# A change to a kernel

A Trainium2 kernel in Tile. Each change is traced through the code before it is run; then its result is given, and at the end why.

## The inputs

From the reference program:

~~~python
D_MODEL = 1024
BATCH = 1
SEQ = 256
DEPTH = 2
PLE_DIM = 256
N_HEADS = 16
HEAD_DIM = 64
ATT_DIM = N_HEADS * HEAD_DIM
NSA_KV_HEADS = 4
NSA_KV_DIM = NSA_KV_HEADS * HEAD_DIM
CMP_BLOCK = 32
CMP_STRIDE = 16
CMP_HIDDEN = 256
SEL_BLOCK = 64
SEL_TOPN = 16
WINDOW = 512
NSA_Q_BLOCK = 64
NSA_PROJ = ATT_DIM + 6 * NSA_KV_DIM + 3 * N_HEADS
MOBA_KV_HEADS = 4
MOBA_KV_DIM = MOBA_KV_HEADS * HEAD_DIM
MOBA_BLOCK = 256
MOBA_TOPK = 3
MOBA_Q_BLOCK = 16
N_GROUPS = 4
EXPERTS_PER_GROUP = 8
N_EXPERTS = N_GROUPS * EXPERTS_PER_GROUP
TOPK_IN_GROUP = 2
D_EXPERT = 128
NORM_EPS = 1e-6
FORCED_SCORE = 1e9
DEPTH_2 = 1
D_MIX = D_MODEL
D_POOL = D_MIX // 2
D_ATTN = D_MIX - D_POOL
POOL_WINDOWS = (2, 4, 8, 16)
N_POOL_GROUPS = len(POOL_WINDOWS)
POOL_GROUP_DIM = D_POOL // N_POOL_GROUPS
N_HEADS_2 = D_ATTN // HEAD_DIM
DILATION_PAIRS = ((128, 1), (512, 4), (2048, 16))
Q_BLOCK = 128
D_PROJ_IN = D_POOL + 3 * D_ATTN
D_FF = 2816
N_MOD = 9
EPS = 1e-6
_drawn_inputs = setup_inputs
def setup_inputs(seed=0):
    out = dict(first_inputs(seed))
    for name, value in second_inputs(seed + 1).items():
        if name != "x":
            out[name + "_2"] = value
    return out
def setup_inputs(seed=0):
    import zlib
    import numpy as np
    out = dict(_drawn_inputs(seed))
    spreads = {}
    factors = {'ln_ple': 2.721,
     'a_ck_pos': 4.009,
     'k_norm_shared': 3.111,
     'b_q_norm': 2.934,
     'moe_b_expert': 3.181,
     'b_ada_2': 4.014,
     'g_ffn1_2': 8.0,
     'g_mix_2': 6.733,
     'pool_scale_2': 8.0,
     'g_ffn2_2': 8.0}
    for name, (base, spread) in spreads.items():
        noise = np.random.default_rng([zlib.crc32(name.encode()), seed]).standard_normal(out[name].shape)
        drawn = base * np.exp(spread * noise) if base else spread * noise
        out[name] = jnp.asarray(drawn.astype(out[name].dtype))
    for name, factor in factors.items():
        out[name] = (out[name] * factor).astype(out[name].dtype)
    return out
~~~

## The kernel

This version passes the check below. Parts that the changes do not touch are left out, as marked.

~~~python
from contextlib import ExitStack
import numpy as np
import concourse.bass as bass
import concourse.tile as tile
from concourse import mybir
F32 = mybir.dt.float32
F32R = mybir.dt.float32r
BF16 = mybir.dt.bfloat16
I32 = mybir.dt.int32
AF = mybir.ActivationFunctionType
OP = mybir.AluOpType
AX = mybir.AxisListType
P = 128
T = 256
D = 1024
KT = 8
# ... lines 17 to 21 left out
class Packed:
    def __init__(self):
        self.at, self.n, self.parts = {}, 0, []
    def add(self, name, a):
        a = np.ascontiguousarray(a, dtype=np.float32).reshape(P, -1)
        self.at[name] = (self.n, a.shape[1])
        self.n += a.shape[1]
        self.parts.append(a)
    def array(self):
        return np.ascontiguousarray(np.concatenate(self.parts, axis=1))
# ... lines 32 to 38 stand in the diff
    n = np.arange(32)[None]
    t = np.arange(T).reshape(2, P)
    d_c = t[:, :, None] - (16 * n[None] + 31)
    d_c = np.where((d_c >= 0) & (n[None] < 15), -d_c, -BIG)
    c.add("dist_c", d_c.transpose(1, 0, 2))
    c.add("valid", (t >= 31).astype(np.float32).T)
# ... lines 45 to 51 stand in the diff
    half = (np.arange(P) // 64)[:, None]
    inv = (np.float64(0.125) / slopes).astype(np.float32)
    c.add("qsc", inv[2 * np.arange(8)[None] + half])
    slopes2 = (2.0 ** (-np.arange(1.0, 9.0))).astype(np.float32)
    inv2 = (0.125 / slopes2).astype(np.float32)
    c.add("qsc2", inv2[2 * np.arange(4)[None] + half])
    mult = ((dist <= 128).astype(np.float32) + (dist % 4 == 0) + (dist % 16 == 0)) * (dist >= 0)
    m.add("dist2", np.where(mult > 0, -dist, -BIG))
    m.add("mult", mult)
    t0 = np.arange(T)
    band = np.zeros((T, 4, T), np.float32)
    for g, w in enumerate((2, 4, 8, 16)):
# ... lines 64 to 66 left out
    m.add("tri", (q < np.arange(P)[None]).astype(np.float32))
    m.add("band", np.concatenate([band[:P].reshape(P, -1), band[P:, :, P:].reshape(P, -1)], axis=1))
    return c, m, slopes, slopes2
def columns(v):
    return np.asarray(v, np.float32).reshape(KT, P).T
def moving_units(w, widths, step=4):
    out, n0 = [], 0
    for width in widths:
        for k0 in range(0, w.shape[0] // P, step):
            b = w[k0 * P:(k0 + step) * P, n0:n0 + width].reshape(-1, P, width)
            out.append(np.ascontiguousarray(b.transpose(1, 0, 2)).ravel())
        n0 += width
    return np.concatenate(out)
def ffn_units(wg, wu, wd):
# ... lines 81 to 87 left out
def lay_out(inp):
    a = {k: np.asarray(v) for k, v in inp.items()}
    c, m, _, _ = shape_constants()
# ... lines 91 to 114 left out
    cols = np.r_[1024:2304, 2560:2608, 2304:2560, 0:1024]
    gu = np.stack([a["moe_w_gate"], a["moe_w_up"]], axis=2).reshape(16, 4, 2, 4, 2, P, P)
# ... lines 117 to 119 left out
    arrays = {
        "x": a["x"][0], "consts": c.array(), "mixc": m.array(), "small": s.array(), "rows": rows, "bias": bias,
        "w_a_in": moving_units(np.ascontiguousarray(w_in[:, cols]), Z_WIDTHS),
        "w_cmp": np.concatenate([moving_units(a[n][0], [256], 8) for n in ("a_ck_w1", "a_cv_w1")]),
# ... lines 124 to 127 left out
        "moe_gu": np.ascontiguousarray(gu), "moe_dn": np.ascontiguousarray(dn),
        "w_gate": np.concatenate([moving_units(a["ple_w_gate"][i], [512, 512]) for i in range(2)]),
        "w_proj": np.concatenate([moving_units(a["ple_w_proj"][i], [D], 2) for i in range(2)]),
# ... lines 131 to 135 left out
        "w_m_out": moving_units(a["w_out_2"][0], [512, 512]),
        "pT": np.ascontiguousarray(a["p"][:, 0].transpose(0, 2, 1)).reshape(2, 2, P, T),
        "b_ada": np.ascontiguousarray(a["b_ada_2"][0]),
    }
    return arrays, c.at, m.at, s.at
class Block:
    def __init__(self, ctx, tc, A, out, c_at, m_at, s_at, dbg=None):
        self.tc, self.nc, self.A, self.out = tc, tc.nc, A, out
        self.c_at, self.m_at, self.s_at, self.dbg = c_at, m_at, s_at, dbg or {}
# ... lines 145 to 151 stand in the diff
        self.wk = pool("work", 2)
        self.st = pool("stat", 2)
        self.pa = pool("pa", 4, space=bass.MemoryType.PSUM)
        self.pb = pool("pb", 4, space=bass.MemoryType.PSUM)
        self.dram = pool("dram", 2, space=bass.MemoryType.DRAM)
        self.flip = 0
    def dump(self, name, ap):
        if name in self.dbg:
            self.nc.gpsimd.dma_start(self.dbg[name], ap)
    def e(self, shape, dtype=F32):
        t = self.ep.tile(shape, dtype, tag="e", name="e")
        return t
    def w4(self, shape, dtype=F32):
        t = self.w4p.tile(shape, dtype, tag="w4", name="w4")
        return t
    def stat(self, shape, tag, dtype=F32, bufs=None):
        t = self.st.tile(shape, dtype, tag=tag, name=tag, bufs=bufs)
        return t
    def psa(self, shape):
        t = self.pa.tile(shape, F32, tag="a", name="a")
        return t
    def psb(self, shape):
        t = self.pb.tile(shape, F32, tag="b", name="b")
        return t
    def c(self, name, lo=0, hi=None):
        o, n = self.c_at[name]
        return self.consts[:, o + lo:o + (n if hi is None else hi)]
    def s(self, name, lo=0, hi=None):
        o, n = self.s_at[name]
        return self.small[:, o + lo:o + (n if hi is None else hi)]
    def copy(self, out, in_, scale=None):
        self.flip ^= 1
        if scale is not None and self.flip:
            self.nc.scalar.activation(out, in_, AF.Identity, scale=scale)
        elif scale is not None:
            self.nc.vector.tensor_scalar(out, in_, scale, None, op0=OP.mult)
        elif self.flip:
            self.nc.scalar.activation(out, in_, AF.Copy)
        else:
            self.nc.vector.tensor_copy(out, in_)
    def unit(self, name, off, n):
        src = self.A[name]
        r = self.raw.tile([P, 2048], F32, tag="raw", name="raw")
        self.nc.sync.dma_start(r[:, :n], bass.AP(tensor=src.tensor, offset=src.offset + off, ap=[[n, P], [1, n]]))
        return r
    def halves(self, raw, n, k):
        nc = self.nc
        m = n // 2
        for i in range(2):
            hi = self.split_p.tile([P, 1024], F32R, tag="hi", name="hi")
            lo = self.split_p.tile([P, 1024], F32R, tag="lo", name="lo")
# ... lines 203 to 206 left out
    def parts(self, hi, lo, src):
        self.nc.scalar.activation(hi, src, AF.Copy)
        self.nc.vector.tensor_tensor(lo, src, hi, op=OP.subtract)
# ... lines 210 to 223 left out
        for _ in range(3):
# ... lines 225 to 227 left out
    def rstd(self):
        nc = self.nc
        ss = self.stat([P, 2, 2], "ss")
        for half in range(2):
            for t in range(2):
                junk = self.w4([P, 512])
                nc.scalar.activation(junk, self.h[:, t, half * 512:(half + 1) * 512], AF.Square,
                                     accum_out=ss[:, t, half:half + 1])
# ... lines 236 to 242 left out
        ps = self.psb([P, 2, T])
# ... lines 244 to 248 left out
    def gained_T(self, gains):
        nc = self.nc
        outs = [(self.e([P, KT, T], F32R), self.e([P, KT, T], F32R)) for _ in gains]
        for k in range(KT // 2):
            ps = self.transposed(self.h, k)
            for g, (hi, lo) in zip(gains, outs):
                for j in range(2):
                    kk = 2 * k + j
# ... lines 257 to 260 left out
    def modulated_T(self, gain, shift, fill):
# ... lines 262 to 264 left out
        hi, lo = self.e([P, KT, T], F32R), self.e([P, KT, T], F32R)
        ps = [self.transposed(self.h, k) for k in range(2)]
# ... lines 267 to 269 left out
        rb = self.wk.tile([P, T], F32, tag="xn", name="rbc", bufs=4)
        nc.vector.tensor_copy(rb, pr)
        for k in range(KT // 2):
            if k >= 2:
                ps.append(self.transposed(self.h, k))
            for j in range(2):
                kk = 2 * k + j
                f = self.wk.tile([P, T], F32, tag="xn", name="xn", bufs=4)
# ... lines 278 to 281 left out
    def dense(self, x, name, widths, put, off=0, K=KT):
        for ci, w in enumerate(widths):
            ps = [self.psa([P, 512]) for _ in range(2)]
            for u in range(K // 4):
                raw = self.unit(name, off, 4 * w)
                off += 4 * P * w
                for k0, hi, lo in self.halves(raw, 4 * w, 4):
                    for kk in range(2):
                        k = 4 * u + k0 + kk
                        for t in range(2):
                            sl = slice(t * P, (t + 1) * P)
# ... lines 293 to 297 left out
    def dense_T(self, x, name, n, put, off):
        ps = [self.psb([P, 2, T]) for _ in range(2)]
        for u in range(2):
            raw = self.unit(name, off, 4 * n * P)
            off += 4 * P * n * P
            for k0, hi, lo in self.halves(raw, 4 * n * P, 4):
                for f in range(n):
                    for kk in range(2):
                        k = 4 * u + k0 + kk
                        sl = slice(f * P, (f + 1) * P)
# ... lines 308 to 312 left out
    def add_h(self, ci, t, ps):
        sl = slice(ci * 512, ci * 512 + 512)
# ... lines 315 to 328 left out
        self.nc.vector.tensor_scalar(qg, sc, gain, None, op0=OP.mult)
# ... lines 330 to 345 left out
    def k_T(self, br, k, gain):
# ... lines 347 to 349 left out
        kd = self.w4([P, 2, 4, 2, 64])
        for t in range(2):
            for hf in range(2):
                nc.vector.tensor_tensor(kd[:, t, :, hf], heads[t], r[:, 4 * t:4 * t + 4, None].to_broadcast([P, 4, 64]),
                                        op=OP.mult)
        kdf = kd.rearrange("p t g h d -> p t (g h d)")
        for i in range(2):
            self.put_k(4 * br + 2 * i, self.transposed(kdf, i), gain)
    def put_k(self, idx, ps, gain):
        nc = self.nc
        for hf, eng in ((0, "s"), (1, "v")):
            sl = slice(64 * hf, 64 * hf + 64)
            dst = self.KB[idx // 4][sl, idx % 4:idx % 4 + 2, hf, :]
            if gain is None:
                self.copy(dst, ps[sl])
            elif eng == "s":
                nc.scalar.activation(dst, ps[sl], AF.Identity, scale=gain[sl])
            else:
                nc.vector.tensor_scalar(dst, ps[sl], gain[sl], None, op0=OP.mult)
    def softmax_T(self, j, kb, QT, slopes, dist, mult, gate):
        nc = self.nc
        s0 = self.psa([P, 2, P])
        nc.tensor.matmul(s0, QT[:, j, 0:P], kb[:, :, 0:P], start=True, stop=True)
        s1 = self.psa([P, 2, T])
        nc.tensor.matmul(s1, QT[:, j, P:T], kb, start=True, stop=True)
# ... lines 375 to 382 stand in the diff
        den = self.stat([P, 4], "den")
        for i, (p, s, a, b) in enumerate(blocks):
            if mult is None:
                nc.scalar.activation(p, p, AF.Exp, bias=m[:, i:i + 1], scale=-1.0, accum_out=den[:, i:i + 1])
            else:
                nc.scalar.activation(p, p, AF.Exp, bias=m[:, i:i + 1], scale=-1.0)
                nc.vector.tensor_tensor_reduce(out=p, in0=p, in1=mult[:, a:b], scale=1.0, scalar=0.0,
                                               op0=OP.mult, op1=OP.add, accum_out=den[:, i:i + 1])
        w = self.stat([P, 4], "w")
        nc.vector.tensor_scalar(den, den, 1e-30, None, op0=OP.max)
        nc.vector.reciprocal(w, den)
        if gate is not None:
            nc.vector.tensor_tensor(w.rearrange("p (t h) -> p t h", t=2), w.rearrange("p (t h) -> p t h", t=2),
                                    gate, op=OP.mult)
        for i, (p, s, a, b) in enumerate(blocks):
            nc.vector.tensor_scalar(p, p, w[:, i:i + 1], None, op0=OP.mult)
        pT = self.pp_p.tile([P, 2, 3 * P], F32, tag="pT", name="pT")
        for hh in range(2):
            ps = self.psb([P, 3 * P])
            nc.tensor.transpose(ps[:, 0:P], p0[:, hh], self.ident)
            nc.tensor.transpose(ps[:, P:2 * P], p1[:, hh, 0:P], self.ident)
            nc.tensor.transpose(ps[:, 2 * P:], p1[:, hh, P:T], self.ident)
            nc.scalar.activation(pT[:, hh], ps, AF.Copy)
        return pT
    def attend(self, oT, pT, v, start, stop):
        mm = self.nc.tensor.matmul
        for hh in range(2):
            mm(oT[64 * hh:64 * hh + 64, :], v(0, hh), pT[:, hh, 0:T], start=start, stop=False)
        for hh in range(2):
            mm(oT[64 * hh:64 * hh + 64, P:T], v(1, hh), pT[:, hh, T:], start=False, stop=stop)
    def compress(self, two):
# ... lines 414 to 417 left out
        for i in range(2):
# ... lines 419 to 434 left out
            for u in range(2):
                raw = self.unit("w_cmp", (2 * i + u) * P * 2048, 2048)
# ... lines 437 to 440 left out
        x2 = self.wk.tile([P, T], F32, tag="xn", name="x2", bufs=4)
# ... lines 442 to 444 left out
        nc.scalar.activation(x2, x2, AF.Tanh, scale=float(np.sqrt(2.0 / np.pi)))
        nc.vector.scalar_tensor_tensor(x2, x2, 1.0, hid, op0=OP.add, op1=OP.mult)
        ps = self.psb([P, 2, P])
# ... lines 448 to 453 left out
        for f in range(2):
            nc.scalar.activation(hk[:, f, :, 0:16], ps[:, f, 0:64].rearrange("p (g n) -> p g n", g=4), AF.Copy,
                                 scale=0.5)
# ... lines 457 to 463 left out
        pv = self.psb([P, 4, 64])
# ... lines 465 to 471 left out
        nc.scalar.activation(junk, pk, AF.Square, accum_out=ss)
# ... lines 473 to 475 left out
        kd = self.wk.tile([P, 2, 64], F32, tag="xn", name="kd", bufs=4)
        for hf in range(2):
            nc.vector.tensor_scalar(kd[:, hf], pk, r, None, op0=OP.mult)
        ps = self.psb([P, 4, 32])
        nc.tensor.transpose(ps.rearrange("p g n -> p (g n)"), kd.rearrange("p h d -> p (h d)"), self.ident)
        for hf in range(2):
            sl = slice(64 * hf, 64 * hf + 64)
            nc.vector.tensor_scalar(self.KC[sl, :, hf], ps[sl], self.s("a_k_norm0")[sl], None, op0=OP.mult)
    def compressed_softmax(self, c, QT, gates, PC):
        nc = self.nc
        pT = self.psb([P, 2, T])
        full = [P, 8, 32]
# ... lines 488 to 492 left out
            p = self.wk.tile(full, F32, tag="xn", name="pc", bufs=4)
# ... lines 494 to 511 left out
    def nsa(self):
# ... lines 513 to 543 left out
        QT = self.e([P, 8, T])
        PC = self.e([P, 4, T])
        aT = None
        def pair(j):
            g = j // 2
            oT = self.psb([P, T])
            for br in range(2):
                pT = self.softmax_T(j, self.KB[br][:, g], QT, self.slopes, self.c("dist"), None,
# ... lines 552 to 571 left out
    def moba(self):
# ... lines 573 to 583 left out
        QT = self.e([P, 8, T])
        off = 0
        for c in range(2):
            q = self.w4([P, 2, 512])
            off = self.dense(xq, "w_b_q", [512], lambda ci, t, ps: self.copy(q[:, t], ps, r[:, t:t + 1]), off)
            self.q_T(QT, c, q, qg)
        aT = (self.e([P, KT, T], F32R), self.e([P, KT, T], F32R))
        for j in range(8):
            g = j // 2
            oT = self.psb([P, T])
            pT = self.softmax_T(j, self.KB[0][:, g], QT, self.slopes, self.c("dist"), None, None)
            self.attend(oT, pT, lambda t, hh: V[:, t, 64 * g:64 * g + 64], True, True)
            self.parts(aT[0][:, j], aT[1][:, j], oT)
            self.fill("moba", j)
            if j == 6:
                self.pp = self.project(1)
        self.dense(aT, "w_b_out", [512, 512], self.add_h)
    def route(self, i, xT, r):
        nc = self.nc
        if i == 0:
            self.tri = self.cp.tile([P, P], BF16, name="tri")
            tri = self.wk.tile([P, P], F32, tag="xn", name="tri_f", bufs=4)
            o, n = self.m_at["tri"]
            nc.gpsimd.dma_start(tri, self.A["mixc"][:, o:o + n])
            nc.vector.tensor_copy(self.tri, tri)
            self.eoff = self.cp.tile([P, 32], BF16, name="eoff")
            nc.vector.tensor_copy(self.eoff, self.c("eoff"))
        bias = self.wk.tile([P, 36], F32, tag="rb", name="rb", bufs=1)
# ... lines 612 to 626 stand in the diff
        gm = self.stat([P, 2], "gm", bufs=1)
        nc.vector.tensor_reduce(gm, lg, axis=AX.X, op=OP.max)
        eq = self.stat([P, 2, 4], "geq", bufs=1)
        nc.vector.tensor_tensor(eq, lg, gm[:, :, None].to_broadcast([P, 2, 4]), op=OP.is_equal)
        nc.vector.tensor_tensor(eq, eq, self.c("rev4")[:, None, :].to_broadcast([P, 2, 4]), op=OP.mult)
        gf = self.stat([P, 2], "gf", bufs=1)
        nc.vector.tensor_reduce(gf, eq, axis=AX.X, op=OP.max)
        nc.vector.tensor_tensor(eq, eq, gf[:, :, None].to_broadcast([P, 2, 4]), op=OP.not_equal)
        le = self.stat([P, 2, 4, 8], "le", bufs=1)
        nc.vector.scalar_tensor_tensor(le, eq[:, :, :, None].to_broadcast([P, 2, 4, 8]), -3e38,
                                       L[:, :, 4:36].rearrange("p t (g e) -> p t g e", g=4), op0=OP.mult, op1=OP.add)
        top = self.stat([P, 2, 8], "top", bufs=1)
        ix = self.stat([P, 2, 8], "ix", mybir.dt.uint32, bufs=1)
        for t in range(2):
            lt = le[:, t].rearrange("p g e -> p (g e)")
            nc.vector.max(top[:, t], lt)
            nc.vector.max_index(ix[:, t], top[:, t], lt)
# ... lines 644 to 646 left out
        nc.vector.tensor_tensor(OH, self.c("iota", 0, 32)[:, None, None, :].to_broadcast([P, 2, 2, 32]),
                                fx[:, :, :, None].to_broadcast([P, 2, 2, 32]), op=OP.is_equal)
        Mb = self.stat([P, 2, 32], "Mb", BF16, bufs=1)
        nc.vector.tensor_tensor(Mb, OH[:, :, 0], OH[:, :, 1], op=OP.add)
        pr = self.psb([P, 2, 32])
        for t in range(2):
            nc.tensor.matmul(pr[:, t], self.ones_b, self.eoff, start=True, stop=False)
            if t:
                nc.tensor.matmul(pr[:, 1], self.ones_b, Mb[:, 0], start=False, stop=False)
# ... lines 656 to 658 left out
        slot = self.stat([P, 2, 2], "slot", bufs=1)
        nc.vector.tensor_reduce(slot, tmp, axis=AX.X, op=OP.add)
        over = self.stat([P, 2, 2], "over", bufs=1)
        nc.vector.scalar_tensor_tensor(over, fx, -float(CAP), slot, op0=OP.mult, op1=OP.add)
        nc.vector.tensor_scalar(over, over, CAP - 0.5, None, op0=OP.is_ge)
        nc.vector.scalar_tensor_tensor(slot, over, 1e6, slot, op0=OP.mult, op1=OP.add)
        return OH, Mb, slot, over, L, gm, top
    def route_rest(self, i, Mb, L, gm, top):
        nc = self.nc
        eg = self.stat([P, 2, 4], "eg", bufs=1)
        nc.vector.tensor_tensor(eg, L[:, :, 0:4], gm[:, :, None].to_broadcast([P, 2, 4]), op=OP.subtract)
        nc.scalar.activation(eg, eg, AF.Exp)
        gw = self.stat([P, 2], "gw", bufs=1)
        nc.vector.tensor_reduce(gw, eg, axis=AX.X, op=OP.add)
        w = self.cp.tile([P, 2, 2], F32, name=f"moe_w{i}")
        ex = self.stat([P, 2], "ex", bufs=1)
        nc.vector.tensor_tensor(ex, top[:, :, 1], top[:, :, 0], op=OP.subtract)
        nc.scalar.activation(ex, ex, AF.Exp)
        den = self.stat([P, 2], "dn", bufs=1)
        nc.vector.scalar_tensor_tensor(den, ex, 1.0, gw, op0=OP.add, op1=OP.mult)
        nc.vector.reciprocal(w[:, :, 0], den)
        nc.vector.tensor_tensor(w[:, :, 1], w[:, :, 0], ex, op=OP.mult)
        pc = self.psb([P, 32])
        for t in range(2):
            nc.tensor.matmul(pc, self.ones_b, Mb[:, t], start=(t == 0), stop=(t == 1))
        full = self.stat([P, 32], "full", bufs=1)
        nc.vector.tensor_scalar(full, pc, CAP + 0.5, None, op0=OP.is_ge)
        n_full = self.stat([P, 1], "nfull", bufs=1)
        nc.vector.tensor_reduce(n_full, full, axis=AX.X, op=OP.add)
        n_full_i = self.stat([P, 1], "nfulli", I32, bufs=1)
# ... lines 689 to 706 stand in the diff
            ps = self.transposed(self.h, k)
# ... lines 708 to 798 stand in the diff
        nc = self.nc
        one = self.stat([P, 32], "one", bufs=1)
        f = self.stat([P, 1], "onef", bufs=1)
        nc.vector.tensor_tensor(one, full, self.c("rev32"), op=OP.mult)
        nc.vector.tensor_reduce(f, one, axis=AX.X, op=OP.max)
        nc.vector.tensor_scalar(one, one, f, None, op0=OP.is_equal)
        nc.vector.tensor_tensor(one, one, full, op=OP.mult)
        nc.vector.tensor_tensor(full, full, one, op=OP.subtract)
        nc.vector.tensor_scalar(f, f, -1.0, 32.0, op0=OP.mult, op1=OP.add)
# ... lines 808 to 810 left out
    def overflow(self, i, xT, r, w, OH, over, full, n_full, first):
        nc = self.nc
        n = nc.values_load(n_full[0:1, 0:1], min_val=0, max_val=32)
        with self.tc.If(n > 0):
            self.whole_expert(i, xT, r, w, OH, over, *first)
        with self.tc.If(n > 1):
            with self.tc.For_i(1, n, 1) as _:
                self.whole_expert(i, xT, r, w, OH, over, *self.next_full(full))
    def whole_expert(self, i, xT, r, w, OH, over, one, ei):
# ... lines 820 to 824 left out
        wg = self.raw.tile([P, KT, 256], F32, tag="raw", name="raw")
        for u in range(4):
            src = self.A["moe_gu"][bass.ds(e4 + 8 * i, 1), u, :, :, bass.ds(e & 3, 1), :]
            nc.sync.dma_start(wg[:, 2 * u:2 * u + 2], src.rearrange("a p k x n -> (a p) k (x n)"))
        wd = self.split_p.tile([P, 2, 512], F32, tag="hi", name="wd")
        for h in range(2):
            src = self.A["moe_dn"][bass.ds(e2 + 16 * i, 1), h, :, bass.ds(e & 1, 1), :]
            nc.sync.dma_start(wd[:, h], src.rearrange("a p x n -> (a p) (x n)"))
        tmp = self.stat([P, 2, 2, 32], "sl", bufs=1)
        nc.vector.tensor_tensor(tmp, OH, one[:, None, None, :].to_broadcast([P, 2, 2, 32]), op=OP.mult)
        mine = self.stat([P, 2, 2], "mine", bufs=1)
        nc.vector.tensor_reduce(mine, tmp, axis=AX.X, op=OP.add)
# ... lines 837 to 839 left out
        nc.vector.tensor_reduce(wt, mine, axis=AX.X, op=OP.add)
        pg = self.psb([P, 2, T])
        for m in range(2):
            for k in range(KT):
                nc.tensor.matmul(pg[:, m], wg[:, k, m * P:(m + 1) * P], xT[:, k], start=(k == 0), stop=(k == KT - 1))
        pr = self.psb([P, T])
        for t in range(2):
            nc.tensor.transpose(pr[:, t * P:(t + 1) * P], r[:, t:t + 1].to_broadcast([P, P]), self.ident)
        rb = self.wk.tile([P, T], F32, tag="xn", name="rbo", bufs=4)
        nc.vector.tensor_copy(rb, pr)
        gu = self.w4([P, 2, T])
        nc.vector.tensor_tensor(gu, pg, rb[:, None, :].to_broadcast([P, 2, T]), op=OP.mult)
        hT = self.wk.tile([P, T], F32, tag="xn", name="hTo", bufs=4)
        nc.scalar.activation(hT, gu[:, 0], AF.Tanh, scale=0.5)
        nc.vector.scalar_tensor_tensor(hT, hT, 1.0, gu[:, 0], op0=OP.add, op1=OP.mult)
        nc.vector.scalar_tensor_tensor(hT, hT, 0.5, gu[:, 1], op0=OP.mult, op1=OP.mult)
# ... lines 856 to 862 stand in the diff
    def project(self, i):
        nc = self.nc
        ph = self.w4([P, 2, T], F32R)
        pl = self.w4([P, 2, T], F32R)
        f = self.w4([P, 2, T])
        nc.gpsimd.dma_start(f, self.A["pT"][i].rearrange("k p t -> p k t"))
        self.parts(ph, pl, f)
        pp = self.e([P, 2, D])
        raw = self.unit("w_proj", i * P * 2048, 2048)
        ws = list(self.halves(raw, 2048, 2))
        for t in range(2):
            sl = slice(t * P, (t + 1) * P)
            for n in range(2):
                ps = self.psa([P, 512])
                for k, hi, lo in ws:
                    self.mm3(ps, (ph[:, k, sl], pl[:, k, sl]),
                             (hi[:, 0, n * 512:(n + 1) * 512], lo[:, 0, n * 512:(n + 1) * 512]), k == 0, k == 1)
                nc.scalar.activation(pp[:, t, n * 512:(n + 1) * 512], ps, AF.Copy, scale=0.5)
        return pp
    def ple(self, i):
# ... lines 883 to 887 left out
        pp = self.pp
        def put(ci, t, ps):
            sl = slice(ci * 512, (ci + 1) * 512)
            g = self.w4([P, 512])
# ... lines 892 to 904 left out
    def ada(self, n):
        nc = self.nc
        v, hf = divmod(n, 2)
        ps = self.psa([P, 512])
        for u in range(2):
            raw = self.unit("w_ada", (2 * n + u) * P * 2048, 2048)
# ... lines 911 to 923 left out
    def add_gated(self, i):
        gt = self.w4([P, D])
        for n in range(2):
# ... lines 927 to 930 left out
            self.nc.scalar.activation(gt[:, n * 512:(n + 1) * 512], ps.rearrange("p k n -> p (k n)"), AF.Copy,
                                      scale=1.0 if i == 1 else 0.5)
        def put(ci, t, ps):
            sl = slice(ci * 512, ci * 512 + 512)
# ... lines 935 to 938 left out
    def ffn(self, i, name):
# ... lines 940 to 944 left out
        def down(n, hT, off, done):
            for u in range(n // 2):
                raw = self.unit(name, off, 2048)
                off += P * 2048
                for k0, hi, lo in self.halves(raw, 2048, 2):
                    f = 2 * u + k0
                    for t in range(2):
                        sl = slice(t * P, (t + 1) * P)
# ... lines 953 to 956 left out
        for n in FF_GROUPS:
            both = self.e([P, 2, 4, T], F32R)
            hT = (both[:, 0], both[:, 1])
            banks = []
            for _ in range(2):
                off = self.dense_T(x, name, n, lambda b, ps: banks.append(ps), off)
            nb = n // 2
            for b in range(nb):
                pg, pu = banks[b], banks[nb + b]
                f = self.w4([P, 2, T])
                nc.scalar.activation(f, pg, AF.Tanh, scale=0.5)
                nc.vector.scalar_tensor_tensor(f, f, 1.0, pg, op0=OP.add, op1=OP.mult)
                nc.vector.scalar_tensor_tensor(f, f, 0.5, pu, op0=OP.mult, op1=OP.mult)
                self.parts(hT[0][:, 2 * b:2 * b + 2], hT[1][:, 2 * b:2 * b + 2], f)
            if pending:
                down(*pending)
            pending = (n, hT, off, done)
            done += n
            off += n * P * D
        down(*pending)
        put = self.add_gated(i)
        for t in range(2):
            for h in range(2):
                put(h, t, acc[t][h])
    def mixer(self):
        nc = self.nc
        x = self.modulated_T(self.mods[:, 4], self.mods[:, 3], ("mixer", 0))
        A = self.A["mixc"]
        o, n = self.m_at["band"]
        band = self.e([P, n])
# ... lines 987 to 994 stand in the diff
        u, v = both[:, 0], both[:, 1]
        QT = self.e([P, 4, T])
        per = D * 512
        self.dense(x, "w_m_in", [512], lambda ci, t, ps: self.copy(u[:, t], ps), off=0)
        def put_q(b, ps):
            for j in range(2):
                nc.scalar.activation(QT[:, 2 * b + j], ps[:, j], AF.Identity, scale=self.c("qsc2", 2 * b + j, 2 * b + j + 1))
        self.dense_T(x, "w_m_in", 4, put_q, per)
        self.dense_T(x, "w_m_in", 4, lambda b, ps: self.put_k(2 * b, ps, None), 2 * per)
        self.dense(x, "w_m_in", [512], lambda ci, t, ps: self.copy(v[:, t], ps), off=3 * per)
        aT = (self.e([P, KT, T], F32R), self.e([P, KT, T], F32R))
        for g in range(4):
            sl = slice(g * P, (g + 1) * P)
            ps = self.psb([P, T])
            nc.tensor.matmul(ps, u[:, 0, sl], b0[:, g], start=True, stop=False)
            nc.tensor.matmul(ps[:, P:], u[:, 1, sl], b1[:, g], start=False, stop=True)
            pl = self.wk.tile([P, T], F32, tag="xn", name="pool", bufs=4)
            self.copy(pl, ps)
            ps = self.psb([P, T])
            nc.tensor.matmul(ps, wp[:, sl], pl, start=True, stop=True)
            nc.scalar.activation(aT[0][:, g], ps, AF.Identity, scale=self.s("pool_scale", g, g + 1))
            nc.vector.scalar_tensor_tensor(aT[1][:, g], ps, self.s("pool_scale", g, g + 1), aT[0][:, g],
# ... lines 1017 to 1023 stand in the diff
    def finish(self):
        nc = self.nc
        r = self.rstd()
        g = self.w4([P, D])
        rows = self.A["rows"]
        nc.gpsimd.dma_start(g, bass.AP(tensor=rows.tensor, offset=rows.offset, ap=[[0, P], [1, D]]))
        o = self.e([P, 2, D])
        for t in range(2):
            nc.vector.scalar_tensor_tensor(o[:, t], self.h[:, t], r[:, t:t + 1], g, op0=OP.mult, op1=OP.mult)
            nc.sync.dma_start(self.out[t * P:(t + 1) * P], o[:, t])
    FILL = {("nsa", j): n for j, n in enumerate(([0], [1], [2], [3], [4], [5], [], []))}
    FILL.update({("moba", j): n for j, n in enumerate(([8], [9], [10], [11], [14], [15], [], []))})
# ... lines 1036 to 1039 left out
    def run(self):
        nc = self.nc
        n_c, n_s = self.A["consts"].shape[1], self.A["small"].shape[1]
        self.h = self.cp.tile([P, 2, D], F32, name="h")
        self.consts = self.cp.tile([P, n_c], F32, name="consts")
        self.small = self.cp.tile([P, n_s], F32, name="small")
        nc.sync.dma_start(self.small, self.A["small"])
        nc.sync.dma_start(self.consts[:, 0:P], self.A["consts"][:, 0:P])
        for t in range(2):
            nc.sync.dma_start(self.h[:, t], self.A["x"][t * P:(t + 1) * P])
        nc.gpsimd.dma_start(self.consts[:, P:], self.A["consts"][:, P:])
        self.ident = self.c("ident")
        self.ones_b = self.cp.tile([P, P], BF16, name="ones_b")
        nc.vector.memset(self.ones_b, 1.0)
        _, _, self.slopes, self.slopes2 = shape_constants()
        self.KB = []
# ... lines 1056 to 1081 left out
def build(tc, A, out, c_at, m_at, s_at, dbg=None):
    with ExitStack() as ctx:
        Block(ctx, tc, A, out, c_at, m_at, s_at, dbg).run()
def kernel(**inputs):
# ... lines 1086 to 1089 left out
    A = {k: nc.dram_tensor("in_" + k, v.shape, mybir.dt.from_np(v.dtype), kind="ExternalInput").ap()
# ... lines 1091 to 1096 left out
~~~

## The check

Each version is built for the chip and then run in the instruction-level simulator with its race detector on. The run must end, and the outputs must be finite and agree with the reference within bounds. A version can fail by a data race, a semaphore race, a deadlock, NaN or inf, wrong values, a read of memory that it has not written, or a refusal by the build. The simulator fills memory that was never written with NaN and refuses most reads of bytes that still belong to an earlier tile. Tile gives a tile its slot at its first write; tiles of one tag take their slots in the order in which the code first writes them, while other ready work may be reordered; a deadlock over slots is found when the kernel is built.

## Change 1, to the kernel above

~~~diff
--- before.py
+++ after.py
@@ -32,7 +32,7 @@
 def shape_constants():
     c, m = Packed(), Packed()
     q = np.arange(P)[:, None]
-    dist = np.concatenate([q - np.arange(P)[None], P + q - np.arange(T)[None]], axis=1)
+    dist = P + q - np.arange(T)[None]
     c.add("ident", np.eye(P))
     c.add("ones", np.ones((P, 1)))
     c.add("dist", np.where(dist >= 0, -dist, -BIG))
@@ -45,7 +45,6 @@
     c.add("iota", np.tile(np.arange(256)[None], (P, 1)))
     c.add("rev4", np.tile(np.arange(4, 0, -1)[None], (P, 1)))
     c.add("eoff", np.tile(CAP / P * np.arange(32)[None], (P, 1)))
-    c.add("sid", np.arange(P)[:, None] + 128.0 * np.arange(8)[None])
     c.add("rev32", np.tile(np.arange(32, 0, -1)[None], (P, 1)))
     slopes = (2.0 ** (-8.0 * np.arange(1, 17) / 16)).astype(np.float32)
     c.add("slope", np.tile(slopes[None], (P, 1)))
@@ -145,7 +144,7 @@
         pool = lambda name, bufs, **kw: ctx.enter_context(tc.tile_pool(name=name, bufs=bufs, **kw))
         self.cp = pool("const", 1)
         self.ep = pool("e", 6)
-        self.raw = pool("raw", 5)
+        self.raw = pool("raw", 6)
         self.split_p = pool("split", 4)
         self.w4p = pool("w4", 5)
         self.pp_p = pool("p", 2)
@@ -375,8 +374,8 @@
         m = self.stat([P, 4], "m")
         p = self.pp_p.tile([P, 6 * P], F32, tag="p", name="p")
         p0, p1 = p[:, 0:2 * P].rearrange("p (h k) -> p h k", h=2), p[:, 2 * P:].rearrange("p (h k) -> p h k", h=2)
-        blocks = [(p0[:, 0], s0[:, 0], 0, P), (p0[:, 1], s0[:, 1], 0, P),
-                  (p1[:, 0], s1[:, 0], P, 3 * P), (p1[:, 1], s1[:, 1], P, 3 * P)]
+        blocks = [(p0[:, 0], s0[:, 0], P, 2 * P), (p0[:, 1], s0[:, 1], P, 2 * P),
+                  (p1[:, 0], s1[:, 0], 0, 2 * P), (p1[:, 1], s1[:, 1], 0, 2 * P)]
         for i, (p, s, a, b) in enumerate(blocks):
             nc.vector.tensor_tensor_reduce(out=p, in0=s, in1=dist[:, a:b], scale=-float(slopes[2 * j + i % 2]),
                                            scalar=3e38, op0=OP.add, op1=OP.min, accum_out=m[:, i:i + 1])
@@ -612,15 +611,12 @@
         b = self.A["bias"]
         nc.gpsimd.dma_start(bias, bass.AP(tensor=b.tensor, offset=b.offset + 36 * i, ap=[[0, P], [1, 36]]))
         wr = self.s(f"router{i}").rearrange("p (k n) -> p k n", n=36)
-        pl = self.psb([P, T])
-        for k in range(KT):
-            nc.tensor.matmul(pl[0:36], wr[:, k], xT[:, k], start=(k == 0), stop=(k == KT - 1))
-        lT = self.wk.tile([36, T], F32, tag="xn", name="lT", bufs=4)
-        nc.vector.tensor_copy(lT, pl[0:36])
         pt = self.psb([P, 2, 36])
         L = self.stat([P, 2, 36], "L", bufs=1)
-        for t in range(2):
-            nc.tensor.transpose(pt[:, t], lT[:, t * P:(t + 1) * P], self.ident[0:36, 0:36])
+        for k in range(KT):
+            for t in range(2):
+                nc.tensor.matmul(pt[:, t], xT[:, k, t * P:(t + 1) * P], wr[:, k], start=(k == 0 and t == 0),
+                                 stop=(k == KT - 1), skip_group_check=True)
         for t in range(2):
             nc.vector.scalar_tensor_tensor(L[:, t], pt[:, t], r[:, t:t + 1], bias, op0=OP.mult, op1=OP.add)
         lg = L[:, :, 0:4]
@@ -689,18 +685,10 @@
         nc.vector.tensor_copy(n_full_i, n_full)
         first = self.next_full(full)
         return w, full, n_full_i, first
-    def on_all(self, src, tag):
-        ps = self.psb([P, 2, T])
-        for c in range(2):
-            for t in range(2):
-                self.nc.tensor.transpose(ps[:, c, t * P:(t + 1) * P], src[:, t, c:c + 1].to_broadcast([P, P]),
-                                         self.ident)
-        r = self.wk.tile([P, 2, T], F32, tag=tag, name=tag, bufs=1)
-        self.copy(r, ps)
-        return r
     def moe(self, i):
         nc = self.nc
         gain = self.s(f"ln_ffn{i}")
+        xh = (self.e([P, 2, D], F32R), self.e([P, 2, D], F32R))
         r = self.rstd()
         xT = self.e([P, KT, T])
         for k in range(4):
@@ -708,91 +696,131 @@
             for j in range(2):
                 kk = 2 * k + j
                 self.copy(xT[:, kk], ps[:, j], gain[:, kk:kk + 1])
+        for t in range(2):
+            self.parts(xh[0][:, t], xh[1][:, t], self.h[:, t])
         OH, Mb, slot, over, L, gm, top = self.route(i, xT, r)
-        xh = (self.e([P, 2, D], F32R), self.e([P, 2, D], F32R))
-        for t in range(2):
-            nc.scalar.activation(xh[0][:, t], self.h[:, t], AF.Identity, scale=r[:, t:t + 1])
-            nc.vector.scalar_tensor_tensor(xh[1][:, t], self.h[:, t], r[:, t:t + 1], xh[0][:, t],
-                                           op0=OP.mult, op1=OP.subtract)
+        rw = self.stat([P, 2, 2, 2], "rw", bufs=1)
         slg = self.stat([P, 4, 2, 2], "slg", bufs=1)
         for gq in range(1, 4):
             nc.vector.tensor_scalar(slg[:, gq], slot, -256.0 * gq, None, op0=OP.add)
-        w = None
-        for gq in range(4):
-            G = self.wk.tile([P, 2, 256], F32R, tag="G", name="G", bufs=1)
+        st = {}
+        def slots(gq):
+            G = self.pp_p.tile([P, 2, 256], F32R, tag="pT", name="G")
+            G1 = [self.pp_p.tile([P, 2, 256], F32, tag="p", name="G1") for _ in range(2)]
             for t in range(2):
-                g1 = self.wk.tile([P, 256], F32, tag="xn", name="g1", bufs=4)
                 at = slg[:, gq, t] if gq else slot[:, t]
-                nc.vector.tensor_scalar(g1, self.c("iota"), at[:, 0:1], None, op0=OP.is_equal)
-                nc.vector.scalar_tensor_tensor(G[:, t], self.c("iota"), at[:, 1:2], g1,
+                nc.vector.tensor_scalar(G1[t][:, 0], self.c("iota"), at[:, 0:1], None, op0=OP.is_equal)
+                nc.vector.scalar_tensor_tensor(G[:, t], self.c("iota"), at[:, 1:2], G1[t][:, 0],
                                                op0=OP.is_equal, op1=OP.add)
-            xg = self.e([P, KT, 256])
-            for k in range(4):
-                ps = self.psb([P, 2, 256])
-                for j in range(2):
-                    sl = slice((2 * k + j) * P, (2 * k + j + 1) * P)
-                    for n, (t, part) in enumerate(((0, 0), (0, 1), (1, 0), (1, 1))):
-                        nc.tensor.matmul(ps[:, j], xh[part][:, t, sl], G[:, t], start=(n == 0), stop=(n == 3))
-                    self.copy(xg[:, 2 * k + j], ps[:, j], gain[:, 2 * k + j:2 * k + j + 1])
-            if w is None:
-                w, full, n_full, first = self.route_rest(i, Mb, L, gm, top)
-                sb = self.on_all(slot, "sb")
-                cwb = self.on_all(w, "cwb")
-            back = []
+                nc.gpsimd.tensor_tensor(G1[t][:, 1], G[:, t], G1[t][:, 0], op=OP.subtract)
+            st[gq] = [G, G1, self.e([P, KT, 256]), [], None]
+        def slot_values(gq):
+            G1 = st[gq][1]
+            pv = self.psb([P, 2, 2])
             for pp in range(2):
-                quad = 2 * gq + pp
-                GT = self.wk.tile([P, T], F32R, tag="GT", name="GT")
-                sid = self.c("sid", quad, quad + 1)
-                cws = self.stat([P, 2], "cws")
-                for c in range(2):
-                    g1 = self.wk.tile([P, 256], F32, tag="xn", name="g1", bufs=4)
-                    nc.vector.scalar_tensor_tensor(g1, sb[:, c], sid, cwb[:, c], op0=OP.is_equal, op1=OP.mult,
-                                                   accum_out=cws[:, c:c + 1])
-                g1 = self.wk.tile([P, 256], F32, tag="xn", name="g1", bufs=4)
-                nc.vector.tensor_scalar(g1, sb[:, 0], sid, None, op0=OP.is_equal)
-                nc.vector.scalar_tensor_tensor(GT, sb[:, 1], sid, g1, op0=OP.is_equal, op1=OP.add)
-                cw = self.stat([P, 1], "cw")
-                nc.vector.tensor_tensor(cw, cws[:, 0:1], cws[:, 1:2], op=OP.add)
-                q8 = 8 * i + quad
-                pg = self.psb([P, 2, P])
-                for u in range(4):
-                    wg = self.unit("moe_gu", (4 * q8 + u) * P * 2048, 2048).rearrange("p (k x n) -> p k x n", k=2, x=4)
-                    for kk in range(2):
-                        k = 2 * u + kk
-                        for x in range(4):
-                            o = pp * P + 32 * x
-                            nc.tensor.matmul(pg[32 * x:32 * x + 32], xg[:, k, o:o + 32], wg[:, kk, x],
-                                             start=(k == 0), stop=(k == KT - 1))
-                hb = self.wk.tile([P, P], F32, tag="hb", name="hb")
-                nc.scalar.activation(hb, pg[:, 0], AF.Tanh, scale=0.5)
-                nc.vector.scalar_tensor_tensor(hb, hb, 1.0, pg[:, 0], op0=OP.add, op1=OP.mult)
-                nc.vector.scalar_tensor_tensor(hb, hb, 0.5, pg[:, 1], op0=OP.mult, op1=OP.mult)
-                pt = self.psb([P, P])
-                nc.tensor.transpose(pt, hb, self.ident)
-                hT = self.wk.tile([P, P], F32, tag="hT", name="hT")
-                nc.scalar.activation(hT, pt, AF.Copy)
-                yh, yl = self.w4([P, D], F32R), self.w4([P, D], F32R)
-                for n in range(2):
-                    py = self.psa([P, 512])
-                    wd = []
-                    for y in range(2):
-                        d = self.split_p.tile([P, 2, 512], F32, tag=("hi", "lo")[y], name="wd")
-                        nc.sync.dma_start(d, self.A["moe_dn"][2 * q8 + y, n])
-                        wd.append(d)
-                    for x in range(4):
-                        nc.tensor.matmul(py[32 * x:32 * x + 32], hT[:, 32 * x:32 * x + 32], wd[x // 2][:, x % 2],
-                                         start=True, stop=True)
-                    sl = slice(n * 512, (n + 1) * 512)
-                    nc.scalar.activation(yh[:, sl], py, AF.Identity, scale=cw)
-                    nc.vector.scalar_tensor_tensor(yl[:, sl], py, cw, yh[:, sl], op0=OP.mult, op1=OP.subtract)
-                back += [(GT, yh), (GT, yl)]
+                for t in range(2):
+                    for c in range(2):
+                        nc.tensor.matmul(pv[:, pp], G1[t][:, c, pp * P:(pp + 1) * P], rw[:, t, c], start=(t + c == 0),
+                                         stop=(t + c == 2))
+            sv = self.stat([P, 2, 2], "sv")
+            nc.vector.tensor_copy(sv, pv)
+            rr = self.stat([P, 2, 2], "rr")
+            nc.vector.tensor_scalar(rr[:, 0], sv[:, :, 0], 0.5, None, op0=OP.mult)
+            nc.vector.tensor_tensor(rr[:, 1], sv[:, :, 0], rr[:, 0], op=OP.mult)
+            st[gq][4] = sv, rr
+        def gather(gq, k):
+            G, _, xg, _, _ = st[gq]
+            ps = self.psb([P, 2, 256])
+            for j in range(2):
+                sl = slice((2 * k + j) * P, (2 * k + j + 1) * P)
+                for n, (t, part) in enumerate(((0, 0), (0, 1), (1, 0), (1, 1))):
+                    nc.tensor.matmul(ps[:, j], xh[part][:, t, sl], G[:, t], start=(n == 0), stop=(n == 3))
+                self.copy(xg[:, 2 * k + j], ps[:, j], gain[:, 2 * k + j:2 * k + j + 1])
+        def gate_up(gq, pp, u):
+            _, _, xg, pgs, _ = st[gq]
+            if u == 0:
+                pgs.append(self.psa([P, 2, P]))
+            q8 = 8 * i + 2 * gq + pp
+            wg = self.unit("moe_gu", (4 * q8 + u) * P * 2048, 2048).rearrange("p (k x n) -> p k x n", k=2, x=4)
+            for kk in range(2):
+                k = 2 * u + kk
+                for x in range(4):
+                    o = pp * P + 32 * x
+                    nc.tensor.matmul(pgs[pp][32 * x:32 * x + 32], xg[:, k, o:o + 32], wg[:, kk, x],
+                                     start=(k == 0), stop=(k == KT - 1))
+        def weights_down(q8):
+            wd = []
+            for n in range(2):
+                for y in range(2):
+                    d = self.split_p.tile([P, 2, 512], F32, tag=("hi", "lo")[y], name="wd")
+                    nc.sync.dma_start(d, self.A["moe_dn"][2 * q8 + y, n])
+                    wd.append(d)
+            return wd
+        def finish(gq, pp, wd):
+            G, _, _, pgs, (sv, rr) = st[gq]
+            pv = self.psb([P, T])
+            for t in range(2):
+                nc.tensor.transpose(pv[:, t * P:(t + 1) * P], G[:, t, pp * P:(pp + 1) * P].bitcast(F32), self.ident)
+            GT = self.wk.tile([P, T], F32R, tag="GT", name="GT")
+            nc.scalar.activation(GT, pv, AF.Copy)
+            cw = sv[:, pp, 1:2]
+            pg = pgs[pp]
+            hb = self.wk.tile([P, P], F32, tag="hb", name="hb")
+            nc.scalar.activation(hb, pg[:, 0], AF.Tanh, scale=rr[:, 0, pp:pp + 1])
+            nc.vector.scalar_tensor_tensor(hb, hb, 1.0, pg[:, 0], op0=OP.add, op1=OP.mult)
+            nc.vector.scalar_tensor_tensor(hb, hb, rr[:, 1, pp:pp + 1], pg[:, 1], op0=OP.mult, op1=OP.mult)
+            pt = self.psb([P, P])
+            nc.tensor.transpose(pt, hb, self.ident)
+            hT = self.wk.tile([P, P], F32, tag="hT", name="hT")
+            nc.scalar.activation(hT, pt, AF.Copy)
+            yh, yl = self.w4([P, D], F32R), self.w4([P, D], F32R)
+            for n in range(2):
+                py = self.psa([P, 512])
+                for x in range(4):
+                    nc.tensor.matmul(py[32 * x:32 * x + 32], hT[:, 32 * x:32 * x + 32], wd[2 * n + x // 2][:, x % 2],
+                                     start=True, stop=True)
+                sl = slice(n * 512, (n + 1) * 512)
+                nc.scalar.activation(yh[:, sl], py, AF.Identity, scale=cw)
+                nc.vector.scalar_tensor_tensor(yl[:, sl], py, cw, yh[:, sl], op0=OP.mult, op1=OP.subtract)
+            return [(GT, yh), (GT, yl)]
+        def combine(back):
             for n in range(2):
                 for t in range(2):
                     ps = self.psa([P, 512])
                     for b, (GT, y) in enumerate(back):
                         nc.tensor.matmul(ps, GT[:, t * P:(t + 1) * P], y[:, n * 512:(n + 1) * 512],
-                                         start=(b == 0), stop=(b == 3))
+                                         start=(b == 0), stop=(b == len(back) - 1))
                     self.add_h(n, t, ps)
+        slots(0)
+        for k in range(4):
+            gather(0, k)
+            if k:
+                gate_up(0, 0, k - 1)
+        gate_up(0, 0, 3)
+        w, full, n_full, first = self.route_rest(i, Mb, L, gm, top)
+        nc.vector.tensor_copy(rw[:, :, :, 0], r[:, :, None].to_broadcast([P, 2, 2]))
+        nc.vector.tensor_copy(rw[:, :, :, 1], w)
+        for gq in range(4):
+            q8 = 8 * i + 2 * gq
+            slot_values(gq)
+            wd0 = weights_down(q8)
+            if gq == 3:
+                wd1 = weights_down(q8 + 1)
+            for u in range(4):
+                gate_up(gq, 1, u)
+            if gq < 3:
+                wd1 = weights_down(q8 + 1)
+                slots(gq + 1)
+                for k in range(4):
+                    gather(gq + 1, k)
+            back = finish(gq, 0, wd0)
+            if gq == 3:
+                combine(back)
+                back = []
+            else:
+                for u in range(4):
+                    gate_up(gq + 1, 0, u)
+            combine(back + finish(gq, 1, wd1))
             if gq == 2:
                 self.overflow(i, xT, r, w, OH, over, full, n_full, first)
     def next_full(self, full):
@@ -856,7 +884,7 @@
         for t in range(2):
             for h in range(2):
                 sl = slice(h * 512, (h + 1) * 512)
-                py = self.psa([P, 512])
+                py = (self.psb if t else self.psa)([P, 512])
                 nc.tensor.matmul(py, hT[:, t * P:(t + 1) * P], wd[:, h], start=True, stop=True)
                 nc.vector.scalar_tensor_tensor(self.h[:, t, sl], py, wt[:, t:t + 1], self.h[:, t, sl],
                                                op0=OP.mult, op1=OP.add)
@@ -987,8 +1015,8 @@
         nc.gpsimd.dma_start(band, A[:, o:o + n])
         b0 = band[:, 0:1024].rearrange("p (g t) -> p g t", g=4)
         b1 = band[:, 1024:].rearrange("p (g t) -> p g t", g=4)
-        dm = self.e([P, 768])
-        nc.gpsimd.dma_start(dm, A[:, 0:768])
+        dm = self.w4([P, 2 * T])
+        nc.gpsimd.dma_start(dm, A[:, 0:2 * T])
         wp = self.w4([P, 512])
         nc.gpsimd.dma_start(wp, self.A["w_pool"])
         both = self.e([P, 2, 2, 512])
@@ -1017,7 +1045,7 @@
                                            op0=OP.mult, op1=OP.subtract)
         for j in range(4):
             oT = self.psb([P, T])
-            pT = self.softmax_T(j, self.KB[0][:, j], QT, self.slopes2, dm[:, 0:384], dm[:, 384:768], None)
+            pT = self.softmax_T(j, self.KB[0][:, j], QT, self.slopes2, dm[:, 0:T], dm[:, T:], None)
             self.attend(oT, pT, lambda t, hh: v[:, t, j * P + 64 * hh:j * P + 64 * hh + 64], True, True)
             self.parts(aT[0][:, 4 + j], aT[1][:, 4 + j], oT)
         self.dense(aT, "w_m_out", [512, 512], self.add_gated(1))
~~~

### Trace

1. The diff, hunk by hunk:
   - `dist` shrinks from 384 to 256 columns, and with it `dist2` and `mult`.
   - The `sid` constant goes.
   - `raw` goes from 5 to 6 slots.
   - `softmax_T` gets new column ranges.
   - The router writes `pt` directly, in one psb bank, with one `start`.
   - `on_all` goes.
   - `moe` is rebuilt: tags e, p, pT, GT, hi/lo, raw, w4, sv, rr, rw and both PSUM pools.
   - `whole_expert` alternates psa and psb.
   - `dm` moves from e to w4.

2. Does the new `dist` hold what both blocks need? It is 128+q-c for c in 0..255. Block 0 reads columns 128..255, and at c=128+k the value is q-k. Blocks 2 and 3 read 0..255 and get 128+q-k, right for queries 128..255. `mult` is computed elementwise from it and uses the same `a:b`. In `mixc`, `dist2` is 0:256 and `mult` 256:512, as the old load of 0:768 with a split at 384 shows they come first. The new load is `A[:, 0:2 * T]`, split at T. These agree.

3. `dm` in w4: [P,512] F32 is 2 KiB, and the tag's largest tile is 4 KiB. It stays live until j=3 of the mixer's attention, with `wp` live until g=3, so two of five slots are held. The printed `softmax_T` and `attend` take no w4 tile, and `add_gated` is called after the last use of `dm`. Three slots remain for any `fill` work. No cycle shows.

4. Router: `start=(k == 0 and t == 0)`. The matmul to `pt[:, 0]` clears the has_written bits of the whole bank over all four quadrants. Does `pt[:, 1]` at k=0, t=1 then add to stale data? The Trainium skill's PSUM page says a matmul without first_mm overwrites where the bit is clear, and groups on disjoint columns may share one initial clear. Columns 0..35 and 36..71 are disjoint. Trips k=1..7 accumulate on both. The shape is lhsT [128,128], rhs [128,36], out [128,36], so the transpose and `lT` are no longer needed.

5. `slots(gq)`: `G1[t][:, 0]` is the one-hot for choice 0, `G` adds choice 1, and GpSimd writes `G1[t][:, 1]` as G minus the first. All operands are in SBUF, which GpSimd can reach. Values are 0 or 1, since a token's two experts differ and overflowing slots carry 1e6. Both halves are written before `slot_values` reads them. G1 takes both slots of tag p; `slots(1)` comes after `slot_values(0)`, the last reader. Tag pT holds G(gq) and G(gq+1); `slots(gq+2)` follows `finish(gq, 1)`. Each tile is 2 KiB in a 3 KiB slot.

6. `slot_values`: flags for (t,c) are (0,0) start, (0,1) and (1,0) neither, (1,1) stop. The start for pp=1 clears the bits of pp=0, whose group is already complete; only data is read afterwards. `rw[:, t, c]` is [P,2]: r and w. Is `rw` written before `slot_values(0)`? Both `tensor_copy` lines precede the gq loop and cover every element. The result is r and w per slot, zero for an empty slot, hence finite downstream.

7. Algebra of `finish`: `xh` is now raw h, so pg holds g/r and u/r in normalised terms. The tanh argument is 0.5·r·pg0, then (tanh+1)·pg0, then times 0.5·r²·pg1. That equals silu(g)·u. `rr[:, 1]` is sv·rr0 = 0.5r². The slot on partition p of half pp matches `G1[..][:, c, pp*P:(pp+1)*P]`. `cw = sv[:, pp, 1:2]` weights the output. GT is the transpose of G through `bitcast(F32)`, written as F32R before matmuls read it.

8. Does reordering break accumulation in `pgs`? `psa([P, 2, P])` is 1 KiB in its own bank. Each x writes quadrant 32x..32x+31 with start at k=0, so the four groups are independent. For half 0 of gq+1, u=0..3 all run before `finish(gq, 1)`, and other PE work lies in other banks.

9. PSUM slots, a deadlock? Psa at gq=0: pgs(0,0), pgs(0,1), then py, py in `finish(0,0)` make four. Then pgs(1,0) needs a slot, and pgs(0,0) is released after `hb`. Later py and the combine tiles rotate through three or more free slots. At gq=2 the overflow block finds only pgs(3,0) live; `whole_expert` uses psa for t=0 and psb for t=1, each evacuated at once. The count holds.

10. Slots of hi and lo, four each: `weights_down` takes two of each. wd0 and wd1 fill them; wd0 of gq+1 waits for `finish(gq, 0)`, which precedes it. At gq=3 wd1(7) is issued before gate_up(3,1) on the same sync queue; it waits for `finish(2, 1)`, whose inputs were loaded earlier. So the queue cannot block on itself. The overflow `wd` is allocated after `combine` at gq=2, with the slots of q8+0 and q8+1 finished.

11. w4: `back` holds two tiles and the second `finish` two, four of five. The next `finish` waits for `combine`, earlier on TensorE. GT has two slots on the same pattern. At gq=3 `combine(back)` with two entries stops at b=1, and the second combine repeats that, so nothing is left open or added twice.

12. Tag e: `xh` twice, `xT`, xg(gq), xg(gq+1) make five; if a `pp` tile is live across `moe`, that makes six of six. xg(2) waits for the last gate_up of xg(0), which precedes it. `xT`, read by overflow at gq=2, is never overwritten, and `add_h` changes only `self.h` after the copies to `xh` and `xT`.

13. SBUF: `raw` adds 8192 B. Tags G, sb and cwb free 6144 B; `dist` and `sid` free 512+32 B; cws and cw go while sv, rr and rw come, some tens of bytes. The net is about +1.5 KB. The total cannot be formed, as constant and stat tiles are in lines left out; the rest of the printed pools leaves it undecided.

14. Weighing: no printed line gives a race, an unwritten read, or a wrong factor. The riskiest new access is the second router group without `start`; the bank-wide clear at k=0, t=0 closes it. The residual doubts are the SBUF total and the unseen lines. The forecast is that the check is passed.

Verdict before the run: it passes the check (chance of passing: 79 in 100).

### Result

The version passed the check.

## Why change 1 passed

A near version deadlocked:

~~~text
DeadlockException: Deadlock detected!
Tile wd_2511 (needed by I-2512, InstDMACopy from kernel.py::742) is waiting for a slot of tag 'hi' of pool 'split' (bufs=4); all of that tag's slots are held by wd_2261, wd_2265, wd_2310, wd_2314.
Tile wd_2513 (needed by I-2514, InstDMACopy from kernel.py::742) is waiting for a slot of tag 'lo' of pool 'split' (bufs=4); all of that tag's slots are held by wd_2263, wd_2267, wd_2312, wd_2316.
Tile G1_2319 (needed by I-2321, InstTensorScalarPtr from kernel.py::712) is waiting for a slot of tag 'p' of pool 'p' (bufs=2); all of that tag's slots are held by G1_2133, G1_2134.
[cut]
~~~

From that version to this one (the hunks that bear on the fault; 2 others are left out):

~~~diff
--- before.py
+++ after.py
@@ -714,7 +714,21 @@
                                                op0=OP.is_equal, op1=OP.add)
                 nc.gpsimd.tensor_tensor(G1[t][:, 1], G[:, t], G1[t][:, 0], op=OP.subtract)
-            st[gq] = (G, G1, self.e([P, KT, 256]), [])
+            st[gq] = [G, G1, self.e([P, KT, 256]), [], None]
+        def slot_values(gq):
+            G1 = st[gq][1]
+            pv = self.psb([P, 2, 2])
+            for pp in range(2):
+                for t in range(2):
+                    for c in range(2):
+                        nc.tensor.matmul(pv[:, pp], G1[t][:, c, pp * P:(pp + 1) * P], rw[:, t, c], start=(t + c == 0),
+                                         stop=(t + c == 2))
+            sv = self.stat([P, 2, 2], "sv")
+            nc.vector.tensor_copy(sv, pv)
+            rr = self.stat([P, 2, 2], "rr")
+            nc.vector.tensor_scalar(rr[:, 0], sv[:, :, 0], 0.5, None, op0=OP.mult)
+            nc.vector.tensor_tensor(rr[:, 1], sv[:, :, 0], rr[:, 0], op=OP.mult)
+            st[gq][4] = sv, rr
         def gather(gq, k):
-            G, _, xg, _ = st[gq]
+            G, _, xg, _, _ = st[gq]
             ps = self.psb([P, 2, 256])
             for j in range(2):
@@ -744,25 +758,16 @@
             return wd
         def finish(gq, pp, wd):
-            G, G1, _, pgs = st[gq]
-            cols = slice(pp * P, (pp + 1) * P)
-            pv = self.psb([P, 2, 256])
+            G, _, _, pgs, (sv, rr) = st[gq]
+            pv = self.psb([P, T])
             for t in range(2):
-                for c in range(2):
-                    nc.tensor.matmul(pv[:, 0, 0:2], G1[t][:, c, cols], rw[:, t, c], start=(t + c == 0),
-                                     stop=(t + c == 2))
-            for t in range(2):
-                nc.tensor.transpose(pv[:, 1, t * P:(t + 1) * P], G[:, t, cols].bitcast(F32), self.ident)
+                nc.tensor.transpose(pv[:, t * P:(t + 1) * P], G[:, t, pp * P:(pp + 1) * P].bitcast(F32), self.ident)
             GT = self.wk.tile([P, T], F32R, tag="GT", name="GT")
-            nc.scalar.activation(GT, pv[:, 1], AF.Copy)
-            sv = self.stat([P, 4], "sv")
-            nc.vector.tensor_copy(sv[:, 0:2], pv[:, 0, 0:2])
-            nc.vector.tensor_scalar(sv[:, 2:3], sv[:, 0:1], 0.5, None, op0=OP.mult)
-            nc.vector.tensor_tensor(sv[:, 3:4], sv[:, 0:1], sv[:, 2:3], op=OP.mult)
-            cw = sv[:, 1:2]
+            nc.scalar.activation(GT, pv, AF.Copy)
+            cw = sv[:, pp, 1:2]
             pg = pgs[pp]
             hb = self.wk.tile([P, P], F32, tag="hb", name="hb")
-            nc.scalar.activation(hb, pg[:, 0], AF.Tanh, scale=sv[:, 2:3])
+            nc.scalar.activation(hb, pg[:, 0], AF.Tanh, scale=rr[:, 0, pp:pp + 1])
             nc.vector.scalar_tensor_tensor(hb, hb, 1.0, pg[:, 0], op0=OP.add, op1=OP.mult)
-            nc.vector.scalar_tensor_tensor(hb, hb, sv[:, 3:4], pg[:, 1], op0=OP.mult, op1=OP.mult)
+            nc.vector.scalar_tensor_tensor(hb, hb, rr[:, 1, pp:pp + 1], pg[:, 1], op0=OP.mult, op1=OP.mult)
             pt = self.psb([P, P])
             nc.tensor.transpose(pt, hb, self.ident)
@@ -798,4 +803,5 @@
         for gq in range(4):
             q8 = 8 * i + 2 * gq
+            slot_values(gq)
             wd0 = weights_down(q8)
             if gq == 3:
~~~

The weakest place is tag `p`, with two slots: `slots(gq)` takes both as `G1`, so `slots(gq + 1)` can write its first `G1` only after the last reader of one tile of the old pair.

In this version that reader is `slot_values(gq)`. It stands at the head of the gq loop, before `slots(gq+1)`, and leaves its results in `sv` and `rr`. From `st[gq]`, `finish` reads only those, `G` and `pgs`.

In the near version `finish(gq, pp, wd)` itself read `G1[t][:, c, cols]`, and both calls of `finish` come after `slots(gq+1)` and its gathers. The message shows it: `G1_2319` waits for tag 'p', held by `G1_2133` and `G1_2134`.

The cycle likely closes through tag `b`. The `pv` of `finish` is first written after the `ps` tiles of `gather(gq+1)`, and those need the `G` built from the new `G1`. The deciding rule, that tiles of one tag are first written in code order, comes from the check's text; the message is cut before any `b` line.

The waits of `wd_2511` and `wd_2513` follow likely from the same stall: the weights that hold 'hi' and 'lo' are released only by `finish`. Two hunks between the versions are not printed; their separate effect was not run.

On a chip. No chip run of this version is shown, and a pass in the simulator leaves that open.

The trace in hindsight. The forecast was right. Step 5 decided it: "`slots(1)` comes after `slot_values(0)`, the last reader" is exactly what the near version lacked. Step 14 nevertheless named the router group as the riskiest access, whereas the deadlock lay in tag `p`.

In step 13 the sum 8192 - 6144 - 544 gives 1504 B, as it says.

The pass settles the open SBUF total of step 13, the fill work of step 3 and the live `pp` tile of step 12, all of which rested on left-out lines.

To carry over. When a loop is software-pipelined so that the next group's tiles are written before the current group is finished, check for each tag with no spare slot that the last reader of the old tiles comes before the next allocation in the code, and does not wait on work that needs it.
